# A change to a kernel

A Trainium2 kernel in Tile for eight cores. Each change is traced through the code before it is run; then its result is given, and at the end why.

## The inputs

From the reference program:

~~~python
D_MODEL = 1024
BATCH = 1
SEQ = 1024
DEPTH = 1
DEC_BATCH = 1
DEC_SEQ = 1024
PAST_LEN = 128
HEAD_DIM = 64
N_HEADS_A = D_MODEL // (2 * HEAD_DIM)
N_HEADS_B = D_MODEL // (2 * HEAD_DIM)
N_KV_B = N_HEADS_B // 4
WIDTH_A = N_HEADS_A * HEAD_DIM
WIDTH_B = N_HEADS_B * HEAD_DIM
MIX_WIDTH = WIDTH_A + WIDTH_B
KV_WIDTH_B = N_KV_B * HEAD_DIM
IN_COLS = 3 * WIDTH_A + WIDTH_B + 2 * KV_WIDTH_B
IN_SPLITS = (WIDTH_A, 2 * WIDTH_A, 3 * WIDTH_A, 3 * WIDTH_A + WIDTH_B, 3 * WIDTH_A + WIDTH_B + KV_WIDTH_B)
DILATED_PATTERNS = ((128, 1), (512, 4), (2048, 16))
N_MEM = 256
N_HEADS_MEM = 4
HEAD_DIM_MEM = D_MODEL // N_HEADS_MEM
D_FF = 2816
CONV_W = 3
GRID_W = 64
ROPE_THETA = 10000.0
Q_BLOCK = 128
LN_EPS = 1e-5
RMS_EPS = 1e-6
kernel_name = 'hybrid_dilated_axial_gqa_encoder'
_first_inputs = setup_float32
_narrow_inputs = setup_float32
~~~

The reference program's inputs, by name, type and shape, before any split over the cores:

~~~text
x_prompt: bfloat16 [1, 1024, 1024]
x_sample: bfloat16 [1, 1024, 1024]
mem_prompt: bfloat16 [1, 256, 1024]
mem_sample: bfloat16 [1, 256, 1024]
w_in: bfloat16 [1, 1024, 2304]
q_norm_g: bfloat16 [1, 64]
k_norm_g: bfloat16 [1, 64]
out_norm_a: bfloat16 [1, 512]
out_norm_b: bfloat16 [1, 512]
w_o: bfloat16 [1, 1024, 1024]
ln1_g: bfloat16 [1, 1024]
ln1_b: bfloat16 [1, 1024]
wc_q: bfloat16 [1, 1024, 1024]
wc_k: bfloat16 [1, 1024, 1024]
wc_v: bfloat16 [1, 1024, 1024]
wc_o: bfloat16 [1, 1024, 1024]
ln2_g: bfloat16 [1, 1024]
ln2_b: bfloat16 [1, 1024]
w_up: bfloat16 [1, 1024, 5632]
conv_w: bfloat16 [1, 3, 2816]
conv_b: bfloat16 [1, 2816]
w_down: bfloat16 [1, 2816, 1024]
ln3_g: bfloat16 [1, 1024]
ln3_b: bfloat16 [1, 1024]
~~~

## The kernel

This version passes the check below. Parts that the changes do not touch are left out, as marked.

~~~python
import math
import ml_dtypes
import numpy as np
import concourse.bass as bass
from concourse import mybir
F32 = mybir.dt.float32
BF = mybir.dt.bfloat16
F16 = mybir.dt.float16
ACT = mybir.ActivationFunctionType
ALU = mybir.AluOpType
AX = mybir.AxisListType
GROUP = [list(range(8))]
CORES = ("core_a", "core_b", "hbm")
NEG = -1.0e30
ALPHA = 2.0 ** 0.25
NFF = 22
def input_shard_spec():
    row = (None, CORES, None)
    col = (None, None, CORES)
    return {"wc_k": col, "wc_v": col, "x_prompt": row, "x_sample": row, "mem_prompt": row, "mem_sample": row}
def _rope(pos, dim):
    inv = 10000.0 ** (-np.arange(0, dim, 2, dtype=np.float64) / dim)
    ang = pos[:, None] * inv[None, :]
    return np.cos(ang), np.sin(ang)
def _tables():
    bf = ml_dtypes.bfloat16
# ... lines 27 to 30 left out
    cr, sr = _rope(t // 64, 32)
    cc, sc = _rope(t % 64, 32)
    cb = np.concatenate([cr, cr, cc, cc], 1)
    sb = np.concatenate([sr, -sr, sc, -sc], 1)
    def lay(m):
        return np.ascontiguousarray(m.reshape(8, 128, 64).transpose(1, 0, 2))
    tac, tas = lay(ca).astype(bf), lay(sa).astype(bf)
    tbc, tbs = lay(cb).astype(np.float32), lay(sb).astype(np.float32)
    p = np.arange(128)[:, None]
    x = np.arange(256)[None, :]
    def band(d):
        return np.where(np.abs(d) <= 64, 0.0, NEG)
    ms = np.stack([band(x - p), band(x - 64 - p), band(x - 128 - p)], 1)
    mt = band(64 + p - x)
# ... lines 45 to 47 left out
    for h in range(2):
        jq = 128 * h + p
        cnt = (np.abs(jq - x) <= 64).astype(np.float64) + ((jq - x) % 4 == 0)
        m23.append(np.where(cnt > 0, np.log(np.maximum(cnt, 1)), NEG))
    m23 = np.stack(m23, 1)
    sel = np.zeros((128, 4, 4, 128))
# ... lines 54 to 57 left out
    masks = np.concatenate([ms, mt4, m23], 1).astype(bf)
    return dict(tac=tac, tas=tas, tbc=tbc, tbs=tbs, masks=masks,
                sel=sel.astype(bf), idb=np.eye(128).astype(bf), idh=np.eye(128).astype(np.float16))
def inst(i):
    return getattr(i, "ins", i)
class K:
    def __init__(self, tc, ins, outs):
        self.tc, self.nc, self.ins, self.outs = tc, tc.nc, ins, outs
        self.flip = 0
    def load(self, out, in_):
        return self.nc.sync.dma_start(out=out, in_=in_)
    def evac(self, out, in_, eng=None):
        if eng is None:
            self.flip += 1
            eng = "v" if self.flip % 2 else "s"
        if eng == "v":
            self.nc.vector.tensor_copy(out, in_)
        else:
            self.nc.scalar.copy(out, in_)
    def s2(self):
        return self.ps.tile([128, 1024], F32, name="s2", tag="S2", bufs=2)
    def p1(self, shape, dtype=F32):
        return self.ps.tile(shape, dtype, name="p1", tag="P1", bufs=1)
    def a1(self, shape, dtype=F32):
        return self.ps.tile(shape, dtype, name="a1", tag="A1", bufs=3)
    def consts(self):
        nc, ins = self.nc, self.ins
        tb = _tables()
        cp = self.cp
        self.idb = cp.tile([128, 128], BF, name="idb")
        self.idh = cp.tile([128, 128], F16, name="idh")
        self.load(self.idb[:], nc.inline_tensor(tb["idb"], "c_idb")[:, :])
        self.tb = tb
    def att_consts(self):
        nc, tb, ap = self.nc, self.tb, self.ap
        ins = self.ins
        self.tac = ap.tile([128, 8, 64], BF, name="tac")
        self.tas = ap.tile([128, 8, 64], BF, name="tas")
        cb = ap.tile([128, 8, 64], F32, name="cb", tag="P12", bufs=2)
        sb = ap.tile([128, 8, 64], F32, name="sb", tag="P12", bufs=2)
        self.load(cb[:], nc.inline_tensor(tb["tbc"], "c_tbc")[:, :, :])
        self.load(sb[:], nc.inline_tensor(tb["tbs"], "c_tbs")[:, :, :])
        gb = ap.tile([128, 128], BF, name="gb")
        self.load(gb[:, 0:64], ins["q_norm_g"][0].partition_broadcast(128))
        self.load(gb[:, 64:128], ins["k_norm_g"][0].partition_broadcast(128))
        self.tbc = ap.tile([128, 8, 128], F32, name="tbc")
        self.tbs = ap.tile([128, 8, 128], F32, name="tbs")
        for t, base in ((self.tbc, cb), (self.tbs, sb)):
            for z in range(2):
                c = slice(64 * z, 64 * z + 64)
                nc.vector.scalar_tensor_tensor(t[:, :, c], base[:], (1.0, 8.0)[z], gb[:, c].unsqueeze(1).to_broadcast([128, 8, 64]),
                                               op0=ALU.mult, op1=ALU.mult)
        self.load(self.tac[:], nc.inline_tensor(tb["tac"], "c_tac")[:, :, :])
        self.load(self.tas[:], nc.inline_tensor(tb["tas"], "c_tas")[:, :, :])
        self.load(self.idh[:], nc.inline_tensor(tb["idh"], "c_idh")[:, :])
        self.masks = ap.tile([128, 7, 256], BF, name="masks")
        self.load(self.masks[:], nc.inline_tensor(tb["masks"], "c_masks")[:, :, :])
        self.sel = ap.tile([128, 4, 4, 128], BF, name="sel")
        self.load(self.sel[:], nc.inline_tensor(tb["sel"], "c_sel")[:, :, :, :])
        self.nhalf = self.cp.tile([128, 16], F32, name="nhalf")
        nc.vector.memset(self.nhalf[:], -0.5)
    def load_win(self):
        nc, ins = self.nc, self.ins
        pid = nc.sync.partition_id()
        w = ins["w_in"][0].rearrange("(k p) n -> p k n", p=128)
        self.win = self.ap.tile([128, 8, 384], BF, name="win")
        grp = pid // 4
        offs = [pid * 64, 512 + pid * 64, 1024 + pid * 64, 2176 + grp * 64, 1536 + pid * 64, 2048 + grp * 64]
        for j, o in enumerate(offs):
            self.load(self.win[:, :, 64 * j:64 * j + 64], w[:, :, bass.ds(o, 64)])
    def own_x(self):
        nc, ins, cp = self.nc, self.ins, self.cp
        self.xown = []
        for n in ("x_prompt", "x_sample"):
            xo = cp.tile([128, 1024], BF, name="xown", tag="xo", bufs=2)
            self.load(xo[:], ins[n][0])
            self.xown.append(xo)
    def own_mem(self):
        self.mo = []
        for n in ("mem_prompt", "mem_sample"):
            mo = self.wp.tile([32, 1024], BF, name="mo", tag="x1", bufs=2)
            self.load(mo[:], self.ins[n][0])
            self.mo.append(mo)
    def gather(self, dst, src):
        with self.tc.collective(replica_groups=GROUP, shared_outs=[dst], sems=1) as cc:
            (r,) = cc.sems
            inc = cc.remote_dma_broadcast_einops(dst, src, remote_sem=r, repeat="R p f -> S p R f")
            cc.wait_inc(r, inc, acquire=[dst])
    def transpose_x(self, b):
        nc = self.nc
        xT = self.cp.tile([128, 8, 1024], BF, name="xT", tag="kva" if b == 0 else "wco", bufs=1)
        ps = self.a1([128, 8, 128], BF)
        for k in range(8):
            nc.tensor.transpose(ps[:, k, :], self.xown[b][:, 128 * k:128 * k + 128], self.idb[:])
        own = self.wp.tile([128, 1024], BF, name="xTo", tag="tT", bufs=3)
        self.evac(own[:], ps[:].rearrange("p k t -> p (k t)"), "v")
        self.gather(xT[:], own[:])
        return xT
    def transpose_mem(self):
        nc = self.nc
        ps = self.a1([128, 8, 2, 32], BF)
        for b in range(2):
            for k in range(8):
                nc.tensor.transpose(ps[:, k, b, :], self.mo[b][:, 128 * k:128 * k + 128], self.idb[0:32, 0:32])
        own = self.wp.tile([128, 512], BF, name="mTo", tag="tT", bufs=3)
        self.evac(own[:], ps[:].rearrange("p k b t -> p (k b t)"), "v")
        self.memT = self.cp.tile([128, 8, 512], BF, name="memT", tag="wq", bufs=1)
        self.gather(self.memT[:], own[:])
    def proj_tiles(self, b):
        nc, ap = self.nc, self.ap
        pa = ap.tile([128, 8, 257], BF, name="pa", tag="pa", bufs=2)
        nc.gpsimd.memset(pa[:, :, 256:257], 1.0)
        qkA = ap.tile([128, 8, 128], BF, name="qkA", tag="qkA", bufs=2)
        qkB = ap.tile([128, 8, 128], F16, name="qkB", tag="qkB", bufs=2)
        self.pj.append((pa, qkA, qkB, {}))
    def proj_mm(self, b, i, n):
        nc = self.nc
        pa, _, _, qkfs = self.pj[b]
        h, o = i // 4, i % 4
        if o == 0:
            qkfs[h] = self.ap.tile([128, 4, 128], F32, name="qkf", tag="qkf", bufs=2)
        qkf = qkfs[h]
        p3 = self.s2()[:].rearrange("p (j n) -> p j n", j=2) if n == 2 else self.a1([128, 1, 384])[:]
        for j in range(n):
            for k in range(8):
                nc.tensor.matmul(p3[:, j, 0:384], lhsT=self.xT[b][:, i + j, 128 * k:128 * k + 128],
                                 rhs=self.win[:, k, :], start=(k == 0), stop=(k == 7))
        nc.scalar.copy(qkf[:, o:o + n, :], p3[:, :, 256:384])
        nc.scalar.copy(pa[:, i:i + n, 0:256], p3[:, :, 0:256])
    def rope(self, b, h):
        nc, ap = self.nc, self.ap
        pa, qkA, qkB, qkfs = self.pj[b]
        qkf = qkfs[h]
        i4 = slice(4 * h, 4 * h + 4)
        sq = ap.tile([128, 4, 128], F32, name="sq", tag="sq", bufs=1)
        nc.scalar.activation(sq[:], qkf[:], ACT.Square)
        u = ap.tile([128, 4, 128], F32, name="u", tag="u", bufs=1)
        w = ap.tile([128, 4, 128], F32, name="w", tag="w", bufs=1)
        nc.vector.tensor_tensor(u[:], qkf[:], self.tbc[:, i4, :], op=ALU.mult)
        ss = ap.tile([128, 8], F32, name="ss", tag="ss", bufs=2)
        nc.vector.tensor_reduce(ss[:], sq[:].rearrange("p i (n e) -> p (i n) e", n=2), axis=AX.X, op=ALU.add)
        rs = ap.tile([128, 8], F32, name="rs", tag="rs", bufs=2)
        nc.vector.tensor_scalar(ss[:], ss[:], 64.0e-6, None, op0=ALU.add)
        nc.gpsimd.tensor_tensor(rs[:], ss[:], self.nhalf[:, 0:8], op=ALU.pow)
        nc.vector.tensor_tensor(w[:], qkf[:], self.tbs[:, i4, :], op=ALU.mult)
        v = lambda t: t[:].rearrange("p i (m h e) -> p (i m) h e", m=4, h=2)
        nc.vector.tensor_tensor(v(u)[:, :, 0, :], v(u)[:, :, 0, :], v(w)[:, :, 1, :], op=ALU.add)
        nc.vector.tensor_tensor(v(u)[:, :, 1, :], v(u)[:, :, 1, :], v(w)[:, :, 0, :], op=ALU.add)
        nc.vector.tensor_tensor(qkB[:, i4, :].rearrange("p i (n e) -> p (i n) e", n=2),
                                u[:].rearrange("p i (n e) -> p (i n) e", n=2),
                                rs[:].unsqueeze(2).to_broadcast([128, 8, 64]), op=ALU.mult)
    def rope_a(self, b, h):
        nc, ap = self.nc, self.ap
        pa, qkA, _, _ = self.pj[b]
        i4 = slice(4 * h, 4 * h + 4)
        ua = ap.tile([128, 4, 128], BF, name="ua", tag="ua", bufs=1)
        wa = ap.tile([128, 4, 128], BF, name="wa", tag="wa", bufs=1)
# ... lines 215 to 220 left out
        nc.vector.tensor_tensor(o[:, :, 1, :], va(ua[:])[:, :, 1, :], va(wa[:])[:, :, 0, :], op=ALU.add)
    def qk_trans(self, b, h):
        nc = self.nc
        _, qkA, qkB, _ = self.pj[b]
# ... lines 225 to 234 left out
    def qk_tiles(self):
        nc, ap = self.nc, self.ap
        self.qk = []
        for b in range(2):
            st = []
            for dt, wrap in ((F16, 0), (BF, 64)):
                qT = ap.tile([128, 1024], dt, name="qT", tag="qT%d" % wrap, bufs=2)
                kT = ap.tile([128, 1024 + wrap], dt, name="kT", tag="kT%d" % wrap, bufs=2)
# ... lines 243 to 247 left out
    def neg_half(self, dst, neg, ident, h, strided=False):
        nc = self.nc
        ps = self.a1([65, 512])
        for a in range(4):
            if strided:
                o, n = ps[64:65, a:512:4], 2 * a + h
            else:
                o, n = ps[64:65, 128 * a:128 * a + 128], 4 * h + a
            nc.tensor.matmul(o, lhsT=neg[:, n:n + 1], rhs=ident[:], start=True, stop=True)
        nc.scalar.copy(dst[64:65, 512 * h:512 * h + 512], ps[64:65, :])
    def b_max(self, b, h, a):
        nc, ap = self.nc, self.ap
        qT, kT = self.qk[b][0:2]
        st = self.at[b]
        if a == 0:
            st["m"] = ap.tile([128, 4], F32, name="mB", tag="mB", bufs=2)
            if h == 0:
                st["neg"] = ap.tile([128, 8], F16, name="negB", tag="negB", bufs=2)
        m = st["m"]
        i = 4 * h + a
        ps = self.s2()
# ... lines 269 to 271 left out
        if a % 2 == 1:
            sc = ap.tile([128, 1024], BF, name="sc", tag="sc", bufs=2)
# ... lines 274 to 279 left out
    def b_neg(self, b, h):
        self.neg_half(self.qk[b][0], self.at[b]["neg"], self.idh, h)
    def b_exp(self, b, h, j):
        nc = self.nc
        qT, kT = self.qk[b][0:2]
        if h == 0 and j == 0:
            self.PB[b] = self.cp.tile([128, 8, 1024], BF, name="PB", tag=("wo", "wco")[b], bufs=1)
        ps = self.s2()
        for z in range(2):
            i = 2 * j + z
            nc.tensor.matmul(ps[:, 512 * z:512 * z + 512], lhsT=kT[:, 128 * i:128 * i + 128],
                             rhs=qT[:, 512 * h:512 * h + 512], start=True, stop=True)
        nc.scalar.activation(self.PB[b][:, 2 * j:2 * j + 2, 512 * h:512 * h + 512], ps[:].rearrange("p (z n) -> p z n", z=2), ACT.Exp)
    def b_pv(self, b, h):
# ... lines 294 to 301 left out
        rd = ap.tile([128, 4], F32, name="rdB", tag="rdB", bufs=2)
# ... lines 303 to 305 left out
    def a_max(self, b, g):
        nc, ap = self.nc, self.ap
        qT, kT = self.qk[b][2:4]
        st = self.at[b]
        if g == 0:
            st["mA"] = ap.tile([128, 16], F32, name="mA", tag="mA", bufs=2)
        m = st["mA"]
        junk = ap.tile([128, 256], BF, name="junk", tag="junk", bufs=2)
        ps = self.a1([128, 2, 256])
# ... lines 315 to 330 left out
        if g == 7:
            st["negA"] = neg = ap.tile([128, 16], BF, name="negA", tag="negA", bufs=2)
            nc.vector.tensor_scalar(neg[:], m[:], -1.0, None, op0=ALU.mult)
            st["qT2"] = qT2 = self.wp.tile([128, 1024], BF, name="qT2", tag="x1", bufs=2)
            nc.vector.tensor_copy(qT2[:], qT[:])
    def a_neg(self, b, i):
        st = self.at[b]
        if i < 2:
            self.neg_half(st["qT2"], st["negA"][:, 8:16], self.idb, i, True)
        else:
            self.neg_half(self.qk[b][2], st["negA"][:, 0:8], self.idb, i - 2)
    def a_exp(self, b, g):
        nc, ap, idb, mk = self.nc, self.ap, self.idb, self.masks
        qT, kT = self.qk[b][2:4]
        st = self.at[b]
        if g == 4:
            st["P12"] = ap.tile([128, 16, 256], BF, name="P12", tag="P12", bufs=2)
        qT2 = st["qT2"]
        ps = self.a1([128, 2, 256])
# ... lines 350 to 363 left out
    def a_values(self, b):
        nc, ap, idb = self.nc, self.ap, self.idb
        pa = self.pj[b][0]
        ps = self.a1([128, 8, 64])
# ... lines 368 to 370 left out
        vsh = ap.tile([128, 8, 65], BF, name="vsh", tag="vsh", bufs=2)
        nc.gpsimd.memset(vsh[:, :, 64:65], 1.0)
        self.evac(vsh[:, :, 0:64], ps[:], "s")
        ps = self.a1([128, 8, 64])
# ... lines 375 to 378 left out
        vcl = ap.tile([128, 8, 65], BF, name="vcl", tag="vcl", bufs=2)
# ... lines 380 to 382 left out
    def a_class(self, b, q):
        nc, ap = self.nc, self.ap
        st = self.at[b]
        if q == 0:
            st["oc"] = ap.tile([128, 8, 66], BF, name="oc", tag="oc", bufs=2)
# ... lines 388 to 397 left out
    def a_final(self, b, h):
        nc, ap = self.nc, self.ap
        st, osend = self.at[b], self.osend[b]
        P1, oc, neg, vsh = st["P12"][:, 0:8, :], st["oc"], st["negA"], st["vsh"]
        if 1:
# ... lines 403 to 413 left out
            mn = ap.tile([128, 4], F32, name="mn", tag="mn", bufs=2)
            d = ap.tile([128, 2, 4], F32, name="d", tag="d", bufs=2)
# ... lines 416 to 419 left out
            wt = ap.tile([128, 2, 4], F32, name="wt", tag="wt", bufs=2)
            nc.scalar.activation(wt[:], d[:], ACT.Exp)
            t1 = ap.tile([128, 2, 4, 65], F32, name="t1", tag="t1", bufs=1)
# ... lines 423 to 425 left out
            rd = ap.tile([128, 4], F32, name="rdA", tag="rdA", bufs=2)
# ... lines 427 to 429 left out
    def exchange(self, osend, mix):
        with self.tc.collective(replica_groups=GROUP, shared_outs=[mix[:]], sems=1) as cc:
            (r,) = cc.sems
            inc = cc.remote_dma_broadcast_einops(mix[:], osend[:], remote_sem=r, rearrange="R p S f -> S p R f")
            cc.wait_inc(r, inc, acquire=[mix[:]])
    def mem_load(self):
        ins = self.ins
        self.wkv = self.wp.tile([128, 2, 8, 128], BF, name="wkv", tag="z", bufs=1)
        self.load(self.wkv[:, 0], ins["wc_k"][0].rearrange("(k p) n -> p k n", p=128))
        self.load(self.wkv[:, 1], ins["wc_v"][0].rearrange("(k p) n -> p k n", p=128))
    def mem_kv(self, step):
        nc = self.nc
        memT = self.memT[:].rearrange("p r (k b t) -> p k b r t", k=8, b=2)
        if step == 0:
            self.kva = self.cp.tile([128, 8, 1024], BF, name="kva", tag="kva", bufs=1)
            self.kv = self.wp.tile([128, 1024], BF, name="kv", tag="nat", bufs=3)
            self.vt = self.wp.tile([128, 512], BF, name="vt", tag="nat", bufs=3)
# ... lines 447 to 461 left out
    def transpose8(self, src, dst):
        ps = self.a1([128, 8, 128], BF)
        for k in range(8):
            self.nc.tensor.transpose(ps[:, k, :], src[:, 128 * k:128 * k + 128], self.idb[:])
        self.evac(dst, ps[:], "v")
    def norm_half(self, st, h, x, ps):
        nc, wp = self.nc, self.wp
        if h == 0:
            st["z"] = wp.tile([128, 1024], F32, name="z", tag="z", bufs=1)
            st["bn"] = wp.tile([128, 2, 6], F32, name="st", tag="st", bufs=2)
        hs = slice(512 * h, 512 * h + 512)
        nc.vector.scalar_tensor_tensor(st["z"][:, hs], x[:, hs], ALPHA, ps, op0=ALU.mult, op1=ALU.add)
        nc.vector.bn_stats(st["bn"][:, h, :], st["z"][:, hs])
    def norm_rest(self, st, g, bb, out, done=None):
        nc, wp, z = self.nc, self.wp, st["z"]
        mv = wp.tile([128, 2], F32, name="mv", tag="mv", bufs=2)
        nc.vector.bn_aggr(mv[:], st["bn"][:].rearrange("p a b -> p (a b)"))
        rs = wp.tile([128, 1], F32, name="rsl", tag="rsl", bufs=2)
        nc.vector.tensor_scalar(rs[:], mv[:, 1:2], 1e-5, None, op0=ALU.add)
        nc.gpsimd.tensor_tensor(rs[:], rs[:], self.nhalf[:, 0:1], op=ALU.pow)
        n = wp.tile([128, 1024], BF, name="n", tag="nat", bufs=3)
        for h in range(2):
            hs = slice(512 * h, 512 * h + 512)
            nc.vector.tensor_scalar(n[:, hs], z[:, hs], mv[:, 0:1], rs[:], op0=ALU.subtract, op1=ALU.mult)
            nc.vector.tensor_tensor(n[:, hs], n[:, hs], g[:, hs], op=ALU.mult)
            nc.vector.tensor_tensor(out[:, hs], n[:, hs], bb[:, hs], op=ALU.add)
            if done:
                done(h, hs)
    def row_half(self, aT, w, h):
        ps = self.a1([128, 512])
        for k in range(8):
            self.nc.tensor.matmul(ps[:], lhsT=aT[:, k, :], rhs=w[:, k, 512 * h:512 * h + 512], start=(k == 0), stop=(k == 7))
        return ps[:]
    def tT(self, name):
        return self.wp.tile([128, 8, 128], BF, name=name, tag="tT", bufs=3)
    def nat(self, name, shape=(128, 1024)):
        return self.wp.tile(list(shape), BF, name=name, tag="nat", bufs=3)
    def p_rms(self, b):
        nc, wp, mix, st = self.nc, self.wp, self.mixes[b], self.po[b]
        ss = wp.tile([128, 2], F32, name="ssp", tag="ssp", bufs=2)
        rs = wp.tile([128, 2], F32, name="rsp", tag="rsp", bufs=2)
        jk = self.nat("jk", (128, 8, 64))
        for t in range(2):
            i = nc.scalar.activation(jk[:], mix[:, :, 64 * t:64 * t + 64], ACT.Square, accum_out=ss[:, t:t + 1])
        self.chain = [i] * 3
        nc.vector.tensor_scalar(ss[:], ss[:], 1.0 / 512, 1e-6, op0=ALU.mult, op1=ALU.add)
        nc.gpsimd.tensor_tensor(rs[:], ss[:], self.nhalf[:, 0:2], op=ALU.pow)
        st["rs"] = rs
    def p_scale(self, b):
        nc, mix, st = self.nc, self.mixes[b], self.po[b]
        st["mn"] = mn = self.nat("mn_")
        for t in range(2):
            nc.vector.scalar_tensor_tensor(mn[:, 512 * t:512 * t + 512].rearrange("p (r e) -> p r e", r=8),
                                           mix[:, :, 64 * t:64 * t + 64], st["rs"][:, t:t + 1],
                                           self.gab[:, 512 * t:512 * t + 512].rearrange("p (r e) -> p r e", r=8),
                                           op0=ALU.mult, op1=ALU.mult)
    def p_trans(self, b, src, name):
        st = self.po[b]
        st[name] = self.tT(name)
        self.transpose8(st[src], st[name][:])
    def p_wo(self, b, h):
        st = self.po[b]
        self.norm_half(st, h, self.xown[b], self.row_half(st["mT"], self.wo, h))
    def p_ln1(self, b):
        st = self.po[b]
        st["x1"] = self.wp.tile([128, 1024], BF, name="x1", tag="x1", bufs=2)
        self.norm_rest(st, self.ln["ln1_g"], self.ln["ln1_b"], st["x1"])
    def p_wq(self, b, u):
        nc, st = self.nc, self.po[b]
        if u == 0:
            st["qT"] = self.tT("cqT")
        ps = self.a1([128, 4, 128])
        for j in range(4):
            e = 4 * u + j
            for k in range(8):
                nc.tensor.matmul(ps[:, j, :], lhsT=self.wq[:, k, 128 * e:128 * e + 128], rhs=st["x1T"][:, k, :],
                                 start=(k == 0), stop=(k == 7))
        self.evac(st["qT"][:, 4 * u:4 * u + 4, :], ps[:], "s")
    def p_s(self, b, u):
        nc, wp, st, kva = self.nc, self.wp, self.po[b], self.kva
        if u == 0:
            st["m"] = wp.tile([128, 4], F32, name="mC", tag="mC", bufs=2)
            st["den"] = wp.tile([128, 4], F32, name="denC", tag="denC", bufs=2)
            st["P"] = self.nat("PC", (128, 4, 256))
        m, den, P, qT = st["m"], st["den"], st["P"], st["qT"]
        ps = self.a1([128, 2, 256])
        for j in range(2):
            h = 2 * u + j
            for z in range(2):
                nc.tensor.matmul(ps[:, j, :], lhsT=qT[:, 2 * h + z, :], rhs=kva[:, 2 * h + z, 256 * b:256 * b + 256],
                                 start=(z == 0), stop=(z == 1))
        nc.vector.tensor_reduce(m[:, 2 * u:2 * u + 2], ps[:], axis=AX.X, op=ALU.max)
        nc.vector.tensor_scalar(m[:, 2 * u:2 * u + 2], m[:, 2 * u:2 * u + 2], -1.0 / 16, None, op0=ALU.mult)
        for j in range(2):
            h = 2 * u + j
            nc.scalar.activation(P[:, h, :], ps[:, j, :], ACT.Exp, bias=m[:, h:h + 1], scale=1.0 / 16,
                                 accum_out=den[:, h:h + 1])
    def p_pn(self, b):
        nc, st = self.nc, self.po[b]
        nc.vector.reciprocal(st["den"][:], st["den"][:])
        Pn = self.nat("PnC", (128, 4, 256))
        for h in range(4):
            nc.vector.tensor_scalar(Pn[:, h, :], st["P"][:, h, :], st["den"][:, h:h + 1], None, op0=ALU.mult)
        st["Pn"] = Pn[:].rearrange("p h m -> p (h m)")
        self.p_trans(b, "Pn", "PT")
    def p_pv(self, b, u):
        nc, st, kva = self.nc, self.po[b], self.kva
        if u == 0:
            st["oT"] = self.tT("coT")
        ps = self.a1([128, 4, 128])
        for j in range(4):
            e = 4 * u + j
            for mt in range(2):
                c = 512 + 128 * (2 * b + mt)
                nc.tensor.matmul(ps[:, j, :], lhsT=kva[:, e, c:c + 128], rhs=st["PT"][:, 2 * (e // 2) + mt, :],
                                 start=(mt == 0), stop=(mt == 1))
        self.evac(st["oT"][:, 4 * u:4 * u + 4, :], ps[:], "s")
    def p_wco(self, b, h):
        st = self.po[b]
        self.norm_half(st, h, st["x1"], self.row_half(st["oT"], self.wco, h))
    def p_ln2(self, b):
        st = self.po[b]
        st["x2"] = self.cp.tile([128, 1024], BF, name="x2", tag="xo", bufs=2)
        self.norm_rest(st, self.ln["ln2_g"], self.ln["ln2_b"], st["x2"])
    def p_halo(self, b):
        nc, wp, st = self.nc, self.wp, self.po[b]
        x2T = st["x2T"] = wp.tile([128, 8, 130], BF, name="x2T", tag="mix", bufs=2)
        self.transpose8(st["x2"], x2T[:, :, 1:129])
        he = wp.tile([128, 16], BF, name="he", tag="he", bufs=2)
        nc.vector.tensor_copy(he[:].rearrange("p (k s) -> p k s", s=2), x2T[:, :, 1:129:127])
        hb = self.hb[b]
        with self.tc.collective(replica_groups=GROUP, shared_outs=[hb[:]], sems=1) as cc:
            (r,) = cc.sems
            inc = cc.remote_dma_broadcast_einops(hb[:, 1:9, :], he[:], remote_sem=r, repeat="R p f -> S p R f")
            cc.wait_inc(r, inc, acquire=[hb[:]])
    def p_edges(self, b):
        nc, x2T, pid = self.nc, self.po[b]["x2T"], self.vpid
        h4 = self.hb[b][:].rearrange("p s (k c) -> p s k c", c=2)
        nc.vector.tensor_copy(x2T[:, :, 0:1], h4[:, bass.ds(pid, 1), :, 1:2].rearrange("p s k c -> p (s k) c"))
        nc.vector.tensor_copy(x2T[:, :, 129:130], h4[:, bass.ds(pid + 2, 1), :, 0:1].rearrange("p s k c -> p (s k) c"))
    def load_wup(self):
        ins, fp = self.ins, self.fp
        wu = ins["w_up"][0].rearrange("(k p) n -> p k n", p=128)
        self.wup = []
        for f0 in range(0, NFF, 3):
            n = 128 * min(3, NFF - f0)
            w = fp.tile([128, 8, 2, n], BF, name="wup%d" % f0)
            for z in range(2):
                for k in (0, 4):
                    self.load_after(w[:, k:k + 4, z, :], wu[:, k:k + 4, 2816 * z + 128 * f0:2816 * z + 128 * f0 + n])
            self.wup.append(w)
    def load_after(self, out, in_):
        i = self.load(out, in_)
        q = self.chain
        sync = mybir.DependencyInfo(mybir.DependencyClass.Sync, mybir.DependencyReason.DATA)
        self.tc.add_manual_dep(inst(i), inst(q[-3]).name, sync, reason="load order")
        q.append(i)
    def ffn(self, b, f0):
        nc, st = self.nc, self.po[b]
        x2T = st["x2T"]
        if f0 == 0:
            st["hT"] = self.fp.tile([128, NFF, 128], BF, name="hT", tag="hT", bufs=2)
        hT = st["hT"]
        if 1:
            nf = min(3, NFF - f0)
            w = self.wup[f0 // 3]
            ps = self.s2()
            vp = ps[:, 512:1024].rearrange("p (j t) -> p j t", t=128)
            gp = ps[:, 0:390].rearrange("p (j t) -> p j t", t=130)
            for j in range(nf):
                for k in range(8):
                    nc.tensor.matmul(vp[:, j, :], lhsT=w[:, k, 1, 128 * j:128 * j + 128], rhs=x2T[:, k, 1:129],
                                     start=(k == 0), stop=(k == 7))
            for j in range(nf):
                for k in range(8):
                    nc.tensor.matmul(gp[:, j, :], lhsT=w[:, k, 0, 128 * j:128 * j + 128], rhs=x2T[:, k, :],
                                     start=(k == 0), stop=(k == 7))
            cg = self.fp.tile([128, 3, 128], F32, name="cg", tag="cg", bufs=2)
            for j in range(nf):
                f = f0 + j
                cw = lambda i: self.cw[:, 22 * i + f:22 * i + f + 1]
                nc.scalar.activation(cg[:, j, :], gp[:, j, 1:129], ACT.Identity, bias=cw(3), scale=cw(1))
                nc.vector.scalar_tensor_tensor(cg[:, j, :], gp[:, j, 0:128], cw(0), cg[:, j, :], op0=ALU.mult, op1=ALU.add)
                nc.vector.scalar_tensor_tensor(cg[:, j, :], gp[:, j, 2:130], cw(2), cg[:, j, :], op0=ALU.mult, op1=ALU.add)
            ge = self.fp.tile([128, 3, 128], BF, name="ge", tag="ge", bufs=1)
            nc.scalar.activation(ge[:, 0:nf, :], cg[:, 0:nf, :], ACT.Gelu)
            nc.vector.tensor_tensor(hT[:, f0:f0 + nf, :], ge[:, 0:nf, :], vp[:, 0:nf, :], op=ALU.mult)
    def down(self, b, n):
        st = self.po[b]
        ps = self.p1([128, 512]) if n == 0 else self.a1([128, 512])
        for f in range(NFF):
            self.nc.tensor.matmul(ps[:], lhsT=st["hT"][:, f, :], rhs=self.wdn(f)[:, 512 * n:512 * n + 512],
                                  start=(f == 0), stop=(f == NFF - 1))
        self.norm_half(st, n, st["x2"], ps[:])
    def finish(self, b):
        nc, wp, st = self.nc, self.wp, self.po[b]
        y = wp.tile([128, 1024], BF, name="y", tag="nat", bufs=3)
        out = self.outs[b][0].rearrange("(i p) d -> p i d", p=128)
        yb = self.cp.tile([128, 2, 8, 512], BF, name="ya", tag="kva", bufs=1)
        def send(h, hs):
            ya = yb[:, h]
            with self.tc.collective(replica_groups=GROUP, shared_outs=[ya], sems=1) as cc:
                (r,) = cc.sems
                inc = cc.remote_dma_broadcast_einops(ya, y[:, hs], remote_sem=r, repeat="R p f -> S p R f")
                cc.wait_inc(r, inc, acquire=[ya])
            self.load(out[:, :, hs], ya)
        self.norm_rest(st, self.ln["ln3_g"], self.ln["ln3_b"], y, send)
    def attention(self):
        wp = self.wp
        c = lambda f, *a: (lambda: f(*a))
        run = lambda items: [f() for f in items]
        def weave(*lists):
            n = max(len(l) for l in lists)
            out = []
            for i in range(n):
                for l in lists:
                    lo, hi = len(l) * i // n, len(l) * (i + 1) // n
                    out += l[lo:hi]
            return out
        def head(b):
            m = [c(self.b_max, b, 0, a) for a in range(4)]
            am = [c(self.a_max, b, g) for g in range(2)]
            return [c(self.a_values, b)] + m + am + [c(self.b_neg, b, 0)]
        def mid(b):
            out = []
            for i in range(4):
                out += [c(self.a_max, b, 2 + i), c(self.b_exp, b, 0, i), c(self.b_max, b, 1, i)]
            return out + [c(self.a_max, b, 6), c(self.a_max, b, 7), c(self.b_neg, b, 1)]
        def tail(b):
            out = []
            for i in range(4):
                out += [c(self.b_exp, b, 1, i), c(self.a_neg, b, i)]
            out += [c(self.a_exp, b, 4), c(self.a_exp, b, 5), c(self.b_pv, b, 0), c(self.a_exp, b, 6), c(self.a_exp, b, 7),
                    c(self.a_exp, b, 0), c(self.b_pv, b, 1), c(self.a_class, b, 0), c(self.a_exp, b, 1), c(self.a_class, b, 1),
                    c(self.a_exp, b, 2), c(self.a_exp, b, 3), c(self.a_final, b, 0), c(self.a_final, b, 1), c(self.send, b)]
            return out
        run([c(self.proj_mm, 0, 0, 2), c(self.proj_mm, 0, 2, 2), c(self.rope, 0, 0), c(self.rope_a, 0, 0), c(self.proj_mm, 0, 4, 2),
             c(self.proj_mm, 0, 6, 2), c(self.rope, 0, 1), c(self.rope_a, 0, 1), c(self.proj_mm, 1, 0, 2), c(self.qk_trans, 0, 0),
             c(self.proj_mm, 1, 2, 2), c(self.rope, 1, 0), c(self.proj_mm, 1, 4, 2), c(self.qk_trans, 0, 1), c(self.a_values, 0),
             c(self.rope_a, 1, 0), c(self.proj_mm, 1, 6, 2)])
        run(head(0)[1:])
        late = [c(self.rope, 1, 1), c(self.rope_a, 1, 1), c(self.qk_trans, 1, 0), c(self.qk_trans, 1, 1)]
        mem = [c(self.mem_kv, i) for i in range(4)]
        run(weave(mid(0), late[:2]) + late[2:])
        run(weave(tail(0) + [c(self.load_w, "wo")], head(1) + mem + [c(self.load_w, "wq")]))
        p0 = self.post_steps(0)
        m1 = mid(1)
        run(m1[:6])
        run(weave(m1[6:] + tail(1), p0[:13]))
        run([c(self.load_w, "wco")] + p0[13:])
    def post_steps(self, b):
        c = lambda f, *a: (lambda: f(*a))
        return [c(self.p_rms, b), c(self.p_scale, b), c(self.p_trans, b, "mn", "mT"), c(self.p_wo, b, 0), c(self.p_wo, b, 1),
                c(self.p_ln1, b), c(self.p_trans, b, "x1", "x1T"), c(self.p_wq, b, 0), c(self.p_wq, b, 1),
                c(self.p_s, b, 0), c(self.p_s, b, 1), c(self.p_pn, b), c(self.p_pv, b, 0), c(self.p_pv, b, 1),
                c(self.p_wco, b, 0), c(self.p_wco, b, 1), c(self.p_ln2, b), c(self.p_halo, b)]
    def rest(self):
        c = lambda f, *a: (lambda: f(*a))
        p1 = self.post_steps(1)
        f = [[c(self.p_edges, b)] + [c(self.ffn, b, g) for g in range(0, NFF, 3)] for b in range(2)]
        run = lambda items: [g() for g in items]
        run(p1[:1])
        self.load_wup()
        run(p1[1:3])
        f0 = f[0]
        out = []
        body = p1[3:]
        for i, g in enumerate(body):
            out.append(g)
            if i % 2 == 1 and f0[1:]:
                out += f0[:2] if i == 1 else f0[:1]
                f0 = f0[2:] if i == 1 else f0[1:]
        run(out + f0)
        self.load_wdown()
        d = [[c(self.down, b, 0), c(self.down, b, 1), c(self.finish, b)] for b in range(2)]
        run(f[1][:5] + d[0] + f[1][5:] + d[1])
    def send(self, b):
        mix = self.wp.tile([128, 8, 128], BF, name="mix", tag="mix", bufs=2)
        self.exchange(self.osend[b], mix)
        self.mixes.append(mix)
    def build(self):
        tc, nc, ins = self.tc, self.nc, self.ins
        self.mixes, self.po = [], [{}, {}]
        with tc.sbuf_pool(name="cp", bufs=1) as cp, tc.sbuf_pool(name="wp", bufs=1) as wp, \
                tc.psum_pool(name="ps", bufs=1) as ps_:
            self.cp, self.wp, self.ps = cp, wp, ps_
            self.consts()
            self.hb = []
            for b in range(2):
                hb = cp.tile([128, 10, 16], BF, name="hb%d" % b)
                nc.gpsimd.memset(hb[:], 0.0)
                self.hb.append(hb)
            self.vpid = nc.vector.partition_id()
            with tc.sbuf_pool(name="ap", bufs=1) as ap:
                self.ap = ap
                self.own_x()
                xT0 = self.transpose_x(0)
                self.own_mem()
                self.load_win()
                xT1 = self.transpose_x(1)
                self.transpose_mem()
                self.att_consts()
                self.qk_tiles()
                self.PB, self.pj = {}, []
                self.at = [{}, {}]
                self.xT = [xT0, xT1]
                for b in range(2):
                    self.proj_tiles(b)
                self.osend = [ap.tile([128, 8, 128], BF, name="osend", tag="osend", bufs=2) for b in range(2)]
                self.load_late(("gab",))
                E = mybir.EngineType
                with tc.manual_schedule(engines={E.PE, E.Activation, E.DVE}):
                    self.attention()
                mixes = self.mixes
                self.conv_consts()
            with tc.sbuf_pool(name="fp", bufs=1, reuse_waits="tile") as fp:
                self.fp = fp
                with tc.manual_schedule(engines={E.PE, E.Activation, E.DVE}):
                    self.rest()
    def load_wdown(self):
        nc, cp, ins = self.nc, self.cp, self.ins
        wd = ins["w_down"][0].rearrange("(f p) n -> p f n", p=128)
        parts = {}
        for tag, f0, nf in (("wo", 6, 8), ("wq", 14, 8), ("wco", 0, 6)):
            w = cp.tile([128, 8, 1024], BF, name="wd_" + tag, tag=tag, bufs=1)
            for f in range(0, nf, 2):
                self.load_after(w[:, f:f + 2, :], wd[:, f0 + f:f0 + f + 2, :])
            for f in range(nf):
                parts[f0 + f] = w[:, f, :]
        for n, tg in (("ln3_g", "ln1_g"), ("ln3_b", "ln1_b")):
            t = cp.tile([128, 1024], BF, name=n, tag=tg, bufs=1)
            self.load(t[:], ins[n][0].partition_broadcast(128))
            self.ln[n] = t
        self.wdn = lambda f: parts[f]
    def load_w(self, a):
        n = {"wo": "w_o", "wq": "wc_q", "wco": "wc_o"}[a]
        w = self.cp.tile([128, 8, 1024], BF, name=a, tag=a, bufs=1)
        src = self.ins[n][0].rearrange("(k p) n -> p k n", p=128)
        for k in range(0, 8, 2):
            self.load(w[:, k:k + 2, :], src[:, k:k + 2, :])
        setattr(self, a, w)
    def load_late(self, names):
        nc, cp, ins = self.nc, self.cp, self.ins
        if "gab" not in names:
            return
        self.mem_load()
        self.gab = cp.tile([128, 1024], BF, name="gab")
        self.load(self.gab[:, 0:512], ins["out_norm_a"][0].partition_broadcast(128))
        self.load(self.gab[:, 512:1024], ins["out_norm_b"][0].partition_broadcast(128))
        self.ln = {}
        for n in ("ln1_g", "ln1_b", "ln2_g", "ln2_b"):
            t = cp.tile([128, 1024], BF, name=n, tag=n, bufs=1)
            self.load(t[:], ins[n][0].partition_broadcast(128))
            self.ln[n] = t
    def conv_consts(self):
        nc, cp, ins = self.nc, self.cp, self.ins
        cwn = cp.tile([88, 128], BF, name="cwn")
        self.load(cwn[0:66, :], ins["conv_w"][0].rearrange("w (f p) -> (w f) p", p=128))
        self.load(cwn[66:88, :], ins["conv_b"][0].rearrange("(f p) -> f p", p=128))
        ps = self.a1([128, 88], BF)
        nc.tensor.transpose(ps[:], cwn[:], self.idb[0:88, 0:88])
        self.cw = cp.tile([128, 88], F32, name="cw")
        nc.vector.tensor_copy(self.cw[:], ps[:])
def kernel(tc, ins, outs):
    K(tc, ins, outs).build()
~~~

## The check

Each version is built for the chip and then run in the instruction-level simulator with its race detector on. The run must end, and the outputs must be finite and agree with the reference within bounds. A version can fail by a data race, a semaphore race, a deadlock, NaN or inf, wrong values, a read of memory that it has not written, or a refusal by the build. The simulator fills memory that was never written with NaN and refuses most reads of bytes that still belong to an earlier tile. Tile gives a tile its slot at its first write; tiles of one tag take their slots in the order in which the code first writes them, while other ready work may be reordered; a deadlock over slots is found when the kernel is built.

## Change 1, to the kernel above

~~~diff
--- before.py
+++ after.py
@@ -75,7 +75,7 @@
         else:
             self.nc.scalar.copy(out, in_)
     def s2(self):
-        return self.ps.tile([128, 1024], F32, name="s2", tag="S2", bufs=2)
+        return self.pw.tile([128, 1024], F32, name="s2", tag="S2", bufs=2)
     def p1(self, shape, dtype=F32):
         return self.ps.tile(shape, dtype, name="p1", tag="P1", bufs=1)
     def a1(self, shape, dtype=F32):
@@ -616,36 +616,38 @@
         sync = mybir.DependencyInfo(mybir.DependencyClass.Sync, mybir.DependencyReason.DATA)
         self.tc.add_manual_dep(inst(i), inst(q[-3]).name, sync, reason="load order")
         q.append(i)
-    def ffn(self, b, f0):
+    def f_mm(self, b, f0):
         nc, st = self.nc, self.po[b]
-        x2T = st["x2T"]
+        x2T, w = st["x2T"], self.wup[f0 // 3]
         if f0 == 0:
             st["hT"] = self.fp.tile([128, NFF, 128], BF, name="hT", tag="hT", bufs=2)
-        hT = st["hT"]
-        if 1:
-            nf = min(3, NFF - f0)
-            w = self.wup[f0 // 3]
-            ps = self.s2()
-            vp = ps[:, 512:1024].rearrange("p (j t) -> p j t", t=128)
-            gp = ps[:, 0:390].rearrange("p (j t) -> p j t", t=130)
+        nf = min(3, NFF - f0)
+        gp = self.pw.tile([128, 3, 130], F32, name="gp", tag="G", bufs=2)
+        vp = self.pw.tile([128, 3, 128], F32, name="vp", tag="V", bufs=2)
+        for o, z, xs in ((gp, 0, slice(0, 130)), (vp, 1, slice(1, 129))):
             for j in range(nf):
                 for k in range(8):
-                    nc.tensor.matmul(vp[:, j, :], lhsT=w[:, k, 1, 128 * j:128 * j + 128], rhs=x2T[:, k, 1:129],
+                    nc.tensor.matmul(o[:, j, :], lhsT=w[:, k, z, 128 * j:128 * j + 128], rhs=x2T[:, k, xs],
                                      start=(k == 0), stop=(k == 7))
-            for j in range(nf):
-                for k in range(8):
-                    nc.tensor.matmul(gp[:, j, :], lhsT=w[:, k, 0, 128 * j:128 * j + 128], rhs=x2T[:, k, :],
-                                     start=(k == 0), stop=(k == 7))
-            cg = self.fp.tile([128, 3, 128], F32, name="cg", tag="cg", bufs=2)
-            for j in range(nf):
-                f = f0 + j
-                cw = lambda i: self.cw[:, 22 * i + f:22 * i + f + 1]
-                nc.scalar.activation(cg[:, j, :], gp[:, j, 1:129], ACT.Identity, bias=cw(3), scale=cw(1))
-                nc.vector.scalar_tensor_tensor(cg[:, j, :], gp[:, j, 0:128], cw(0), cg[:, j, :], op0=ALU.mult, op1=ALU.add)
-                nc.vector.scalar_tensor_tensor(cg[:, j, :], gp[:, j, 2:130], cw(2), cg[:, j, :], op0=ALU.mult, op1=ALU.add)
-            ge = self.fp.tile([128, 3, 128], BF, name="ge", tag="ge", bufs=1)
-            nc.scalar.activation(ge[:, 0:nf, :], cg[:, 0:nf, :], ACT.Gelu)
-            nc.vector.tensor_tensor(hT[:, f0:f0 + nf, :], ge[:, 0:nf, :], vp[:, 0:nf, :], op=ALU.mult)
+        st["f", f0] = gp, vp
+    def f_conv(self, b, f0):
+        nc, st = self.nc, self.po[b]
+        gp, vp = st["f", f0]
+        cg = self.fp.tile([128, 3, 128], F32, name="cg", tag="cg", bufs=2)
+        fs = [(j, lambda i, f=f0 + j: self.cw[:, 22 * i + f:22 * i + f + 1]) for j in range(min(3, NFF - f0))]
+        for j, cw in fs:
+            nc.scalar.activation(cg[:, j, :], gp[:, j, 1:129], ACT.Identity, bias=cw(3), scale=cw(1))
+        for i in (0, 2):
+            for j, cw in fs:
+                nc.vector.scalar_tensor_tensor(cg[:, j, :], gp[:, j, i:i + 128], cw(i), cg[:, j, :], op0=ALU.mult, op1=ALU.add)
+        st["f", f0] = cg, vp
+    def f_act(self, b, f0):
+        nc, st = self.nc, self.po[b]
+        cg, vp = st["f", f0]
+        nf = min(3, NFF - f0)
+        ge = self.fp.tile([128, 3, 128], BF, name="ge", tag="ge", bufs=1)
+        nc.scalar.activation(ge[:, 0:nf, :], cg[:, 0:nf, :], ACT.Gelu)
+        nc.vector.tensor_tensor(st["hT"][:, f0:f0 + nf, :], ge[:, 0:nf, :], vp[:, 0:nf, :], op=ALU.mult)
     def down(self, b, n):
         st = self.po[b]
         ps = self.p1([128, 512]) if n == 0 else self.a1([128, 512])
@@ -700,41 +702,42 @@
              c(self.proj_mm, 1, 2, 2), c(self.rope, 1, 0), c(self.proj_mm, 1, 4, 2), c(self.qk_trans, 0, 1), c(self.a_values, 0),
              c(self.rope_a, 1, 0), c(self.proj_mm, 1, 6, 2)])
         run(head(0)[1:])
-        late = [c(self.rope, 1, 1), c(self.rope_a, 1, 1), c(self.qk_trans, 1, 0), c(self.qk_trans, 1, 1)]
+        late = [self.conv_consts, c(self.rope, 1, 1), c(self.rope_a, 1, 1), c(self.qk_trans, 1, 0), c(self.qk_trans, 1, 1)]
         mem = [c(self.mem_kv, i) for i in range(4)]
         run(weave(mid(0), late[:2]) + late[2:])
         run(weave(tail(0) + [c(self.load_w, "wo")], head(1) + mem + [c(self.load_w, "wq")]))
-        p0 = self.post_steps(0)
         m1 = mid(1)
         run(m1[:6])
-        run(weave(m1[6:] + tail(1), p0[:13]))
-        run([c(self.load_w, "wco")] + p0[13:])
-    def post_steps(self, b):
-        c = lambda f, *a: (lambda: f(*a))
-        return [c(self.p_rms, b), c(self.p_scale, b), c(self.p_trans, b, "mn", "mT"), c(self.p_wo, b, 0), c(self.p_wo, b, 1),
-                c(self.p_ln1, b), c(self.p_trans, b, "x1", "x1T"), c(self.p_wq, b, 0), c(self.p_wq, b, 1),
-                c(self.p_s, b, 0), c(self.p_s, b, 1), c(self.p_pn, b), c(self.p_pv, b, 0), c(self.p_pv, b, 1),
-                c(self.p_wco, b, 0), c(self.p_wco, b, 1), c(self.p_ln2, b), c(self.p_halo, b)]
+        run(weave(m1[6:] + tail(1), self.steps("0rms 0sc 0tm 0wo0 0wo1 0ln1 0tx")))
+        self.load_w("wco")
+    def steps(self, text):
+        return [(lambda t=t: self.step(t)) for t in text.split()]
+    def step(self, t):
+        b, n = int(t[0]), t[1:]
+        table = dict(rms=self.p_rms, sc=self.p_scale, ln1=self.p_ln1, pn=self.p_pn, ln2=self.p_ln2, halo=self.p_halo,
+                     edge=self.p_edges, fin=self.finish)
+        if n in table:
+            return table[n](b)
+        if n in ("tm", "tx"):
+            return self.p_trans(b, *(("mn", "mT") if n == "tm" else ("x1", "x1T")))
+        u = int(n[-1])
+        if n[0] == "F":
+            self.f_mm(b, 3 * u)
+            if u:
+                self.f_act(b, 3 * u - 3)
+            self.f_conv(b, 3 * u)
+            if u == 7:
+                self.f_act(b, 3 * u)
+            return
+        dict(wo=self.p_wo, wq=self.p_wq, s=self.p_s, pv=self.p_pv, wco=self.p_wco, d=self.down)[n[:-1]](b, u)
     def rest(self):
-        c = lambda f, *a: (lambda: f(*a))
-        p1 = self.post_steps(1)
-        f = [[c(self.p_edges, b)] + [c(self.ffn, b, g) for g in range(0, NFF, 3)] for b in range(2)]
-        run = lambda items: [g() for g in items]
-        run(p1[:1])
+        run = lambda t: [g() for g in self.steps(t)]
+        run("0wq0 0wq1 1rms")
         self.load_wup()
-        run(p1[1:3])
-        f0 = f[0]
-        out = []
-        body = p1[3:]
-        for i, g in enumerate(body):
-            out.append(g)
-            if i % 2 == 1 and f0[1:]:
-                out += f0[:2] if i == 1 else f0[:1]
-                f0 = f0[2:] if i == 1 else f0[1:]
-        run(out + f0)
+        run("1sc 0s0 0s1 1tm 0pn 1wo0 0pv0 1wo1 0pv1 1ln1 0wco0 0wco1 1tx 0ln2 1wq0 1wq1 0halo 1s0 1s1 0edge "
+            "0F0 1pn 0F1 1pv0 1pv1 1wco0 1wco1 0F2 1ln2 0F3 0F4 1halo 0F5 0F6 1edge 0F7")
         self.load_wdown()
-        d = [[c(self.down, b, 0), c(self.down, b, 1), c(self.finish, b)] for b in range(2)]
-        run(f[1][:5] + d[0] + f[1][5:] + d[1])
+        run("1F0 1F1 1F2 1F3 1F4 1F5 1F6 1F7 0d0 0d1 0fin 1d0 1d1 1fin")
     def send(self, b):
         mix = self.wp.tile([128, 8, 128], BF, name="mix", tag="mix", bufs=2)
         self.exchange(self.osend[b], mix)
@@ -752,8 +755,8 @@
                 nc.gpsimd.memset(hb[:], 0.0)
                 self.hb.append(hb)
             self.vpid = nc.vector.partition_id()
-            with tc.sbuf_pool(name="ap", bufs=1) as ap:
-                self.ap = ap
+            with tc.sbuf_pool(name="ap", bufs=1) as ap, tc.psum_pool(name="pw", bufs=1) as pw:
+                self.ap, self.pw = ap, pw
                 self.own_x()
                 xT0 = self.transpose_x(0)
                 self.own_mem()
@@ -769,13 +772,13 @@
                     self.proj_tiles(b)
                 self.osend = [ap.tile([128, 8, 128], BF, name="osend", tag="osend", bufs=2) for b in range(2)]
                 self.load_late(("gab",))
+                self.cwn_load()
                 E = mybir.EngineType
                 with tc.manual_schedule(engines={E.PE, E.Activation, E.DVE}):
                     self.attention()
-                mixes = self.mixes
-                self.conv_consts()
-            with tc.sbuf_pool(name="fp", bufs=1, reuse_waits="tile") as fp:
-                self.fp = fp
+            with tc.sbuf_pool(name="fp", bufs=1, reuse_waits="tile") as fp, \
+                    tc.psum_pool(name="pf", bufs=1, reuse_waits="tile") as pw:
+                self.fp, self.pw = fp, pw
                 with tc.manual_schedule(engines={E.PE, E.Activation, E.DVE}):
                     self.rest()
     def load_wdown(self):
@@ -814,13 +817,15 @@
             self.load(t[:], ins[n][0].partition_broadcast(128))
             self.ln[n] = t
     def conv_consts(self):
-        nc, cp, ins = self.nc, self.cp, self.ins
-        cwn = cp.tile([88, 128], BF, name="cwn")
-        self.load(cwn[0:66, :], ins["conv_w"][0].rearrange("w (f p) -> (w f) p", p=128))
-        self.load(cwn[66:88, :], ins["conv_b"][0].rearrange("(f p) -> f p", p=128))
+        nc, cp, cwn = self.nc, self.cp, self.cwn
         ps = self.a1([128, 88], BF)
         nc.tensor.transpose(ps[:], cwn[:], self.idb[0:88, 0:88])
         self.cw = cp.tile([128, 88], F32, name="cw")
         nc.vector.tensor_copy(self.cw[:], ps[:])
+    def cwn_load(self):
+        cp, ins = self.cp, self.ins
+        self.cwn = cwn = cp.tile([88, 128], BF, name="cwn")
+        self.load(cwn[0:66, :], ins["conv_w"][0].rearrange("w (f p) -> (w f) p", p=128))
+        self.load(cwn[66:88, :], ins["conv_b"][0].rearrange("(f p) -> f p", p=128))
 def kernel(tc, ins, outs):
     K(tc, ins, outs).build()
~~~

### Trace

**1. Diff, hunk by hunk.**
- `s2`: tag S2 (2 slots, 4 KiB each) moves from pool `ps` to `self.pw`.
- `ffn` is split into `f_mm`, `f_conv`, `f_act`; new PSUM tags G and V, two slots each; handover through `st["f", f0]`.
- `attention`: `conv_consts` joins `late`; only seven steps of b=0 remain in the weave; `load_w("wco")` follows.
- `steps`/`step` replace `post_steps` with a text table; `rest` gets a new order.
- `build`: pool `pw` beside `ap`, then pool `pf` beside `fp`; `cwn_load` runs before attention.
- `conv_consts` loses its two loads to `cwn_load`.

**2. PSUM space.** `ps` keeps P1 (1 bank) and A1 (3 banks). `pw` holds S2, 2 × 4 KiB = 4 banks. The sum is 8, and the Trainium skill's PSUM page gives 8 banks of 2 KiB. In the second phase, G is 3·130·4 = 1560 bytes and V is 1536 bytes, one bank per slot, so 4 banks, again 8 in all. Can an S2 request arrive after `pw` closes? The printed callers are `proj_mm`, `b_max` and `b_exp`, all in attention; `down` uses P1 and A1. The space holds.

**3. G and V by hand.** Step F0 runs `f_mm(0)` (G0, V0) and `f_conv(0)`, which finishes G0. F1 runs `f_mm(1)` (G1, V1), then `f_act(0)` reads V0, then `f_conv(1)`. F2 needs a third V: V0 was finished by `f_act(0)`, which is written before it. Middle trip F4: V2 was read by `f_act` in F3, V3 is live, V4 takes the other slot. Last trip F7: f0 = 21, nf = 1, `f_mm(21)`, `f_act(18)`, `f_conv(21)`, `f_act(21)`. The next batch's F0 then finds no debt. Two slots suffice in the fixed PE/ACT/DVE order.

**4. Does `cg` or `hT` disagree?** `f_conv` allocates `cg(u)`, and `f_act(u)` reads it before `f_conv(u+1)`; tag cg has two slots. `st["f", f0] = cg, vp` replaces the pair before `f_act` unpacks it. `hT` is created at f0 = 0 and first written by the first `f_act`; both batches fit its two slots, and all 22 columns are written (7·3 + 1) before `down`. The lambda binds `f=f0 + j` as a default, so each j keeps its own column.

**5. Arithmetic and operands.** `slice(0,130)` with z=0 gives the gate and `slice(1,129)` with z=1 the value, as before. Taps 0 and 2 read `gp[:, j, i:i + 128]`, giving 0:128 and 2:130. Each vector instruction has one PSUM tensor input, within the PSUM page's limit of one. Three matmul groups share a bank: does a later `start` spoil an earlier one? They run one after another, and that page says `first_mm` clears bits, not data; a finished group adds nothing more. This closes.

**6. Reuse of S2 banks by G and V.** Could PE write G while ACT still reads an S2 tile? `pf` is opened with `reuse_waits="tile"`. Independently, `0F0` reads `x2T` after `0edge`, whose data comes through `0ln2`, `0wco` and the evacuations by ACT in `p_pv`. Those follow the last `b_exp` on ACT's strict FIFO, and DVE work is likewise behind the earlier `b_max` readers. The semaphores carrying that data order the accesses.

**7. Convolution table.** `self.cwn` is set by `cwn_load` before `attention`; its two loads cover rows 0–66 and 66–88, all 88 that the transpose reads. `late[:2]` is now `conv_consts` and `rope(1,1)`; `rope_a(1,1)` moves to `late[2:]`, still before `qk_trans(1,·)`. `self.cw` is written long before `f_conv`. The A1 tile there is consumed in the same call.

**8. Tag z (one slot).** Sequence: wkv, 0wo0/0wo1/0ln1, 1wo0/1wo1/1ln1, 0wco0/0wco1/0ln2, 1wco0/1wco1/1ln2, then the downs. Between 0wco1 and 0ln2 stands only 1tx; between 1wco1 and 1ln2 only 0F2. Neither allocates z, and `0pv0` between 1wo0 and 1wo1 does not either. No owner is waited on before its last read has been written.

**9. Tag tT (three slots).** First writes: xTo, xTo, mTo, mT0, x1T0, cqT0, mT1, PT0, coT0, x1T1, cqT1, PT1, coT1. At mT1, mT0 was read last in 0wo1. At PT0, x1T0 ended at 0wq1 and cqT0 at 0s1. At coT0 the live ones are mT1 and PT0, with one slot left. At x1T1, mT1 ended at 1wo1, PT0 at 0pv1, coT0 at 0wco1. Enough throughout.

**10. Tag nat (three slots).** In `rest`: jk1, mn1, PC0, PnC0, n, n, PC1, PnC1, n. At PnC0, mn1 was finished by 1tm and jk1 earlier. PC1 lives from 1s0 to 1pn with at most PnC1 beside it. Could 1pn wait on something later? No; every earlier owner except PC1 has ended.

**11. Tags x1, xo, mix, kva.** Weave of 32 and 7 items: 0ln1 lands at trip 28, while `a_max(1,7)`, which writes the second qT2, is trip 8, so x1 order is mo, mo, qT2, qT2, x1, x1. At 1ln1, x1 of b=0 still lives until 0wco1, and the freed qT2 supplies the second slot. x2 follows the `p_wo` reads of xown. x2T0 at 0halo and x2T1 at 1halo come after 0sc and 1sc. `ya` follows 1pv1, the last kva read.

**12. Weights and loads.** `1rms` sets `self.chain` immediately before `load_wup`, so `q[-3]` exists. `load_wdown` follows 1wo1, 1wq1 and 1wco1, which free wo, wq, wco. The `wco` load follows PB[1]'s last reader in tail(1). `ln3` reuses ln1 after 1ln1. No load waits on work requiring that load.

**13. Names, halos, hidden lines.** "ln1" and "ln2" meet the table before `int(n[-1])`; "s0", "wco1", "d0" resolve by `n[:-1]`. `0edge` and `1edge` stand after their halos and before F0. Lines of `a_class`, `a_exp`, `b_pv`, `mem_kv` are left out; their A1 use is not visible and no failure is inferred from it.

**14. Weighing.** No fault was found. The riskiest new access is the write of G and V into S2's former banks, closed by `reuse_waits="tile"` and the data path through `x2T`; next is V's life across two steps, closed by `f_act(b, 3 * u - 3)` before the third allocation. The forecast is that the version will pass, with hidden A1 use as the remaining uncertainty.

Verdict before the run: it passes the check (chance of passing: 87 in 100).

### Result

The version passed the check.

## Why change 1 passed

A near version deadlocked:

~~~text
concourse.bass_interp.DeadlockException: Deadlock detected!
Tile ln3_g_2517 (needed by I-2518, InstDMACopy from kernel.py::68) is waiting for a slot of tag 'ln1_g' of pool 'cp' (bufs=1); all of that tag's slots are held by ln1_g_252.
Tile ln3_b_2519 (needed by I-2520, InstDMACopy from kernel.py::68) is waiting for a slot of tag 'ln1_b' of pool 'cp' (bufs=1); all of that tag's slots are held by ln1_b_254.
Tile z_1781 (needed by I-1783, InstTensorScalarPtr from kernel.py::473) is waiting for a slot of tag 'z' (without tag= or offset=, a tile's tag is its name) of pool 'wp' (bufs=1); all of that tag's slots are held by z_1736.
[cut]
~~~

From that version to this one:

~~~diff
--- before.py
+++ after.py
@@ -735,5 +735,5 @@
         run("0wq0 0wq1 1rms")
         self.load_wup()
-        run("1sc 0s0 0s1 1tm 0pn 1wo0 0pv0 0pv1 1wo1 0wco0 0wco1 1ln1 0ln2 1tx 1wq0 0halo 1wq1 1s0 1s1 0edge "
+        run("1sc 0s0 0s1 1tm 0pn 1wo0 0pv0 1wo1 0pv1 1ln1 0wco0 0wco1 1tx 0ln2 1wq0 1wq1 0halo 1s0 1s1 0edge "
             "0F0 1pn 0F1 1pv0 1pv1 1wco0 1wco1 0F2 1ln2 0F3 0F4 1halo 0F5 0F6 1edge 0F7")
         self.load_wdown()
~~~

The order that could most easily have broken is that of the single slot of tag `z`. `norm_half` takes it at `h == 0` (`st["z"] = wp.tile(... tag="z", bufs=1)`), and `norm_rest`, the last reader, gives it back. `rest` runs `1wo0 0pv0 1wo1 0pv1 1ln1 0wco0 0wco1 1tx 0ln2`: `1ln1` stands before `0wco0`, so batch 1's z is finished before batch 0 asks for the slot.

The near version wrote `1wo1 0wco0 0wco1 1ln1 0ln2`. There `0wco0` writes a new z while batch 1's z still awaits `1ln1`. Both are Vector work, and `rest` runs under `tc.manual_schedule` with `E.DVE` among its engines, so the written order holds: the z write blocks Vector, and the release lies behind it. The message fits: `z_1781`, needed by I-1783, waits for the slot held by `z_1736`, likely the z of `1wo0`. The `ln3_g` and `ln3_b` loads are consequences, because `1ln1` is the last reader of `ln1_g` and `ln1_b`.

The deciding rule comes from the code (`bufs=1` and a fixed order), and the message confirms it. The near version gave no program; the passing run shows nothing about the chip.

The trace in hindsight. The forecast was right. Step 8 decided it: its list puts 1ln1 ahead of 0wco0, and the step confirms that nothing between a take and its release allocates z; it left `0pv1`, between `1wo1` and `1ln1`, unnamed, and that call takes no z. Step 14 ranked the PSUM reuse as riskiest, while the near version's run shows the z order was the narrower place. Step 10's list for tag nat stops at `1ln2` and leaves out the n and y that each `fin` takes; its three slots still suffice, since at most batch 0's y and batch 1's n and y are held together. The recounts hold: 8 banks, a weave of 32 and 7, `0ln1` at trip 28, `a_max(1,7)` at trip 8. Steps 6, 11 and 12 rested partly on left-out lines of `b_max`, `a_exp` and `b_pv`, and step 6 also on unprinted behaviour of `reuse_waits`; the result settles that these caused no failure in the simulator.

To carry over. When steps of two batches are interleaved by hand under a fixed engine order, list every take and last read of each one-slot tag, and check that each last read is written before the other batch's next take.
